# A change to a kernel

A Trainium2 kernel in Tile for eight cores. Each change is traced through the code before it is run; then its result is given, and at the end why.

## The reference

~~~python
import jax, jax.numpy as jnp
from jax import lax
import numpy as np
D_MODEL = 2048
BATCH = 1
SEQ = 256
DEPTH = 2
PLE_DIM = 256
N_MIXERS = 2
RET_HEADS = 8
RET_QK_DIM = D_MODEL // RET_HEADS
RET_V_DIM = 2 * D_MODEL // RET_HEADS
RET_PROJ = 2 * RET_HEADS * RET_QK_DIM + 2 * RET_HEADS * RET_V_DIM
RET_CHUNK = 128
ROPE_BASE = 10000.0
POOL_WIDTH = 2 * D_MODEL
POOL_WINDOWS = (2, 4, 8, 16)
POOL_GROUPS = len(POOL_WINDOWS)
POOL_GROUP_DIM = POOL_WIDTH // POOL_GROUPS
N_RET_LAYERS = (DEPTH + 1) // 2
N_POOL_LAYERS = DEPTH // 2
NORM_EPS = 1e-6
GN_EPS = 1e-5
kernel_name = "retnet_pool_interleaved_hybrid"
def rms_norm(x, gain):
    x32 = x.astype(jnp.float32)
    y = x32 * lax.rsqrt(jnp.mean(x32 * x32, axis=-1, keepdims=True) + NORM_EPS)
    return (y * gain.astype(jnp.float32)).astype(x.dtype)
def rotate_pairs(x, cos, sin):
    xr = x.reshape(x.shape[:-1] + (x.shape[-1] // 2, 2))
    x0, x1 = xr[..., 0], xr[..., 1]
    out = jnp.stack([x0 * cos - x1 * sin, x1 * cos + x0 * sin], axis=-1)
    return out.reshape(x.shape)
def retention_branch(xn, w_in, w_out):
    b, s, _ = xn.shape
    h, dk, dv, c = RET_HEADS, RET_QK_DIM, RET_V_DIM, RET_CHUNK
    n = s // c
    f32 = jnp.float32
    q, k, v, g = jnp.split(xn @ w_in, [h * dk, 2 * h * dk, 2 * h * dk + h * dv], axis=-1)
    q = q.reshape(b, s, h, dk).astype(f32)
    k = k.reshape(b, s, h, dk).astype(f32)
    v = v.reshape(b, s, h, dv).astype(f32)
    pos = jnp.arange(s, dtype=f32)
    freq = ROPE_BASE ** (-jnp.linspace(0.0, 1.0, dk // 2, dtype=f32))
    ang = pos[:, None] * freq[None, :]
    cos = jnp.cos(ang)[None, :, None, :]
    sin = jnp.sin(ang)[None, :, None, :]
    q = rotate_pairs(q, cos, sin)
    k = rotate_pairs(k, cos, sin) * (dk ** -0.5)
    log_gamma = jnp.log1p(-(2.0 ** (-5.0 - jnp.arange(h, dtype=f32))))
    idx = jnp.arange(c, dtype=f32)
    diff = idx[:, None] - idx[None, :]
    inner_decay = jnp.where(diff[None] >= 0,
                            jnp.exp(jnp.maximum(diff, 0.0)[None] * log_gamma[:, None, None]),
                            0.0)
    q_decay = jnp.exp((idx + 1.0)[:, None] * log_gamma[None, :])
    k_decay = jnp.exp((c - 1.0 - idx)[:, None] * log_gamma[None, :])
    chunk_decay = jnp.exp(c * log_gamma)
    qc = q.reshape(b, n, c, h, dk)
    kc = k.reshape(b, n, c, h, dk)
    vc = v.reshape(b, n, c, h, dv)
    scores = jnp.einsum('bnihd,bnjhd->bnhij', qc, kc) * inner_decay
    y_inner = jnp.einsum('bnhij,bnjhv->bnihv', scores, vc)
    def step(state, inp):
        q_n, k_n, v_n = inp
        y = jnp.einsum('bihd,bhdv->bihv', q_n, state) * q_decay[None, :, :, None]
        state = state * chunk_decay[None, :, None, None] + jnp.einsum(
            'bjhd,bjhv->bhdv', k_n * k_decay[None, :, :, None], v_n)
        return state, y
    state0 = jnp.zeros((b, h, dk, dv), f32)
    _, y_cross = lax.scan(step, state0, (jnp.moveaxis(qc, 1, 0), jnp.moveaxis(kc, 1, 0),
                                         jnp.moveaxis(vc, 1, 0)))
    y = (y_inner + jnp.moveaxis(y_cross, 0, 1)).reshape(b, s, h, dv)
    mu = jnp.mean(y, axis=-1, keepdims=True)
    var = jnp.mean(jnp.square(y - mu), axis=-1, keepdims=True)
    y = ((y - mu) * lax.rsqrt(var + GN_EPS)).reshape(b, s, h * dv).astype(xn.dtype)
    return (jax.nn.silu(g) * y) @ w_out
def pool_branch(xn, w_in, w_group, scale, w_out):
    b, s, _ = xn.shape
    u, g = jnp.split(xn @ w_in, 2, axis=-1)
    u32 = u.astype(jnp.float32)
    csum = jnp.cumsum(u32, axis=1)
    t = jnp.arange(s)
    outs = []
    for gi, w in enumerate(POOL_WINDOWS):
        lo, hi = gi * POOL_GROUP_DIM, (gi + 1) * POOL_GROUP_DIM
        c_g = csum[..., lo:hi]
        c_lag = jnp.pad(c_g, ((0, 0), (w, 0), (0, 0)))[:, :s]
        cnt = jnp.minimum(t + 1, w).astype(jnp.float32)[None, :, None]
        outs.append((c_g - c_lag) / cnt - u32[..., lo:hi])
    d = jnp.stack(outs, axis=2).astype(xn.dtype)
    mixed = jnp.einsum('bsgc,gce->bsge', d, w_group).reshape(b, s, POOL_WIDTH) * scale
    return (mixed * jax.nn.silu(g)) @ w_out
def setup_float32(seed: int = 0) -> dict:
    key = jax.random.key(0)
    ks = jax.random.split(key, 16)
    nrm = jax.random.normal
    f32 = jnp.float32
    x = nrm(ks[0], (BATCH, SEQ, D_MODEL), f32)
    p = nrm(ks[1], (DEPTH, BATCH, SEQ, PLE_DIM), f32)
    ret_norm = 1.0 + 0.02 * nrm(ks[2], (N_RET_LAYERS, D_MODEL), f32)
    ret_w_in = nrm(ks[3], (N_RET_LAYERS, D_MODEL, RET_PROJ), f32) * D_MODEL ** -0.5
    ret_w_out = nrm(ks[4], (N_RET_LAYERS, RET_HEADS * RET_V_DIM, D_MODEL), f32) * (RET_HEADS * RET_V_DIM) ** -0.5
    pool_norm = 1.0 + 0.02 * nrm(ks[5], (N_POOL_LAYERS, D_MODEL), f32)
    pool_w_in = nrm(ks[6], (N_POOL_LAYERS, D_MODEL, 2 * POOL_WIDTH), f32) * D_MODEL ** -0.5
    pool_w_group = nrm(ks[7], (N_POOL_LAYERS, POOL_GROUPS, POOL_GROUP_DIM, POOL_GROUP_DIM), f32) * POOL_GROUP_DIM ** -0.5
    pool_scale = 1.0 + 0.1 * nrm(ks[8], (N_POOL_LAYERS, POOL_WIDTH), f32)
    pool_w_out = nrm(ks[9], (N_POOL_LAYERS, POOL_WIDTH, D_MODEL), f32) * POOL_WIDTH ** -0.5
    ple_norm = 1.0 + 0.02 * nrm(ks[10], (DEPTH, D_MODEL), f32)
    ple_w_gate = nrm(ks[11], (DEPTH, D_MODEL, D_MODEL), f32) * D_MODEL ** -0.5
    ple_w_proj = nrm(ks[12], (DEPTH, PLE_DIM, D_MODEL), f32) * PLE_DIM ** -0.5
    final_norm = 1.0 + 0.02 * nrm(ks[13], (D_MODEL,), f32)
    return {"x": x, "p": p, "ret_norm": ret_norm, "ret_w_in": ret_w_in, "ret_w_out": ret_w_out,
            "pool_norm": pool_norm, "pool_w_in": pool_w_in, "pool_w_group": pool_w_group,
            "pool_scale": pool_scale, "pool_w_out": pool_w_out, "ple_norm": ple_norm,
            "ple_w_gate": ple_w_gate, "ple_w_proj": ple_w_proj, "final_norm": final_norm}
def reference_float32(x, p, ret_norm, ret_w_in, ret_w_out, pool_norm, pool_w_in, pool_w_group,
              pool_scale, pool_w_out, ple_norm, ple_w_gate, ple_w_proj, final_norm):
    h = x
    for i in range(DEPTH):
        j = i // N_MIXERS
        if i % N_MIXERS == 0:
            h = h + retention_branch(rms_norm(h, ret_norm[j]), ret_w_in[j], ret_w_out[j])
        else:
            h = h + pool_branch(rms_norm(h, pool_norm[j]), pool_w_in[j], pool_w_group[j],
                                pool_scale[j], pool_w_out[j])
        gate = jax.nn.sigmoid(rms_norm(h, ple_norm[i]) @ ple_w_gate[i])
        h = h + gate * (p[i] @ ple_w_proj[i])
    return rms_norm(h, final_norm)
_drawn_inputs = setup_float32
def setup_float32(seed=0):
    import zlib
    import numpy as np
    out = dict(_drawn_inputs(seed))
    spreads = {}
    factors = {'ret_norm': 2.847, 'pool_norm': 5.36, 'ple_norm': 50.847, 'final_norm': 7.686}
    for name, (base, spread) in spreads.items():
        noise = np.random.default_rng([zlib.crc32(name.encode()), seed]).standard_normal(out[name].shape)
        drawn = base * np.exp(spread * noise) if base else spread * noise
        out[name] = __import__('jax').numpy.asarray(drawn.astype(out[name].dtype))
    for name, factor in factors.items():
        out[name] = (out[name] * factor).astype(out[name].dtype)
    return out
def setup_inputs():
    return {k: jnp.asarray(v).astype(jnp.bfloat16) for k, v in setup_float32(0).items()}
def reference(**inputs):
    out = reference_float32(**{k: v.astype(jnp.float32) for k, v in inputs.items()})
    return jax.tree.map(lambda v: v.astype(jnp.bfloat16), out)
~~~

## The kernel

This version passes the check below.

~~~python
import numpy as np
import ml_dtypes
import concourse.bass as bass
import concourse.tile as tile
from concourse import mybir
from concourse.libnrt import ArmIdentity
from concourse.replica_groups import get_dma_mask_from_physical
BF = mybir.dt.bfloat16
F32 = mybir.dt.float32
ALU = mybir.AluOpType
ACTF = mybir.ActivationFunctionType
P = 128
D = 2048
S = 256
DK = 256
DV = 512
HEADS = 8
NEPS = 1e-6
GEPS = 1e-5
WINDOWS = (2, 4, 8, 16)
DEPTH = 4
ALL8 = ("core_a", "core_b", "hbm")
GROUPS = [list(range(8))]
ARMS = [ArmIdentity(i, n=128) for i in range(128)]
LOG = {a.logical: i for i, a in enumerate(ARMS)}
PAS = {a.logical: a.pa for a in ARMS}
def input_shard_spec():
    return {
        "ret_w_out": (None, None, ALL8),
        "pool_norm": (None, ALL8),
        "pool_w_group": (None, ("core_a", "core_b"), None, "hbm"),
        "pool_scale": (None, ALL8),
        "pool_w_out": (None, None, ALL8),
        "ple_norm": (None, ALL8),
        "ple_w_gate": (None, None, ALL8),
        "ple_w_proj": (None, None, ALL8),
        "final_norm": (ALL8,),
    }
def _rope_tables():
    freq = 10000.0 ** (-np.linspace(0.0, 1.0, DK // 2, dtype=np.float32))
    ang = freq.astype(np.float32)[:, None] * np.arange(S, dtype=np.float32)[None, :]
    cs = np.stack([np.cos(ang.astype(np.float64)), np.sin(ang.astype(np.float64))], axis=1)
    return np.ascontiguousarray(cs.astype(ml_dtypes.bfloat16))
def _core_tables():
    lg = np.log1p(-(2.0 ** (-5.0 - np.arange(HEADS, dtype=np.float64))))
    s = np.arange(P)[:, None]
    t = np.arange(P)[None, :]
    d0 = (t - s).astype(np.float64)
    out = np.zeros((HEADS, P, 416), np.float64)
    for r in range(HEADS):
        w = WINDOWS[r // 2]
        inside = (s <= t) & (s > t - w)
        eye = np.eye(P)
        out[r, :, 0:128] = np.where(d0 >= 0, np.exp(np.maximum(d0, 0) * lg[r]), 0.0) * DK ** -0.5
        out[r, :, 128:256] = np.exp((d0 + P) * lg[r]) * DK ** -0.5
        out[r, :, 256:384] = inside / w - eye
        out[r, :, 384:400] = (inside / np.minimum(t + 1, w) - eye)[:, 0:16]
        out[r, :, 400:416] = ((s > t + P - w) / w)[:, 0:16]
    return np.ascontiguousarray(out.astype(ml_dtypes.bfloat16))
class Stream:
    def __init__(self):
        self.now = 0.0
        self.jobs = []
        self.n = 0
    def later(self, delay, fn):
        self.n += 1
        self.jobs.append((self.now + delay, self.n, fn))
        self.jobs.sort()
    def step(self, ns):
        self.now += ns
        while self.jobs and self.jobs[0][0] <= self.now:
            self.jobs.pop(0)[2]()
    def flush(self):
        while self.jobs:
            t, _, fn = self.jobs.pop(0)
            self.now = max(self.now, t)
            fn()
def kernel(tc, ins, outs):
    nc = tc.nc
    out = outs[0]
    rope_c = nc.inline_tensor(_rope_tables(), name="rope_c")
    core_c = nc.inline_tensor(_core_tables(), name="core_c")
    ET = mybir.EngineType
    with (
        tc.sbuf_pool(name="sb", bufs=1) as sb,
        tc.psum_pool(name="ps", bufs=1) as ps,
        tc.manual_schedule(engines={ET.PE, ET.SP, ET.Activation, ET.DVE, ET.Pool}),
    ):
        def T(shape, dt=BF, name=None, tag=None, bufs=1):
            return sb.tile(shape, dt, name=name, tag=tag or name, bufs=bufs)
        mmn = [0]
        def mmps(shape):
            mmn[0] += 1
            return ps.tile(shape, F32, name=f"mm{mmn[0]}", tag="mm", bufs=5)
        def tpps(shape):
            mmn[0] += 1
            return ps.tile(shape, BF, name=f"tp{mmn[0]}", tag="tp", bufs=3)
        st = Stream()
        def mm(o, l, r, start, stop):
            nc.tensor.matmul(o, l, r, start=start, stop=stop)
            st.step(r.free_size() / 1.95 if hasattr(r, "free_size") else 130)
        zr = [[T([P, 8, 256], name=f"zr{h}{e}") for e in range(2)] for h in range(2)]
        hr = [[[T([P, 8, 65], F32, name=f"hr{x}{h}{c}") for c in range(2)] for h in range(2)] for x in range(2)]
        hr += hr
        z2r = zr
        dr = [T([P, 512], name=f"dr{h}") for h in range(2)]
        shared = [t[:] for a in zr for t in a]
        shared += [t[:] for x in hr[:2] for a in x for t in a] + [t[:] for t in dr]
        flight = []
        waiting = []
        SYNC = mybir.DependencyInfo(mybir.DependencyClass.Sync, mybir.DependencyReason.DATA)
        def hold(event):
            waiting.append([event, None])
        def event(name, inst):
            for w in waiting:
                if w[0] == name:
                    tc.add_manual_dep(w[1].ins, inst.ins.name, SYNC, reason="exchange first")
        def ld(o, i, gated=True, eng=None):
            ins_ = (eng or nc.sync).dma_start(out=o, in_=i)
            if gated and len(flight) >= DEPTH:
                tc.add_manual_dep(ins_.ins, flight[-DEPTH].ins.name, SYNC, reason="queue depth")
            for w in waiting:
                if w[1] is None:
                    w[1] = ins_
            if gated is not None:
                flight.append(ins_)
        xx = T([P, 2, 4096], name="xx")
        xs = xx[:, 0, :].rearrange("p (h d) -> p h d", h=2)
        xT = xx[:, 1, :].rearrange("p (j s) -> p j s", s=S)
        xv = ins["x"][0].rearrange("(h p) d -> p h d", p=P)
        wz = T([P, 512], name="wz")
        nc.vector.memset(wz[:], 0.0)
        onesq = T([P, P], name="onesq")
        nc.vector.memset(onesq[:], 1.0)
        mhalf = T([P, 1], F32, name="mhalf")
        nc.vector.memset(mhalf[:], -0.5)
        ident = T([P, P], name="ident")
        nc.gpsimd.affine_select(out=ident[:], in_=onesq[:], pattern=[[-1, P]], compare_op=ALU.is_equal,
                                fill=0.0, base=0, channel_multiplier=1)
        def ldx(c0, c1):
            ld(xs[:, :, c0 * 128:c1 * 128], xv[:, :, c0 * 128:c1 * 128], False)
        ldx(0, 4)
        gst = T([16, P], name="gst")
        ld(gst[:], ins["ret_norm"][0].rearrange("(j p) -> j p", p=P), False)
        ldx(4, 8)
        pid = nc.sync.partition_id()
        hb = pid % 2
        pidp = nc.gpsimd.partition_id()
        pida = nc.scalar.partition_id()
        wq = T([P, 16, 256], name="wq")
        wk = T([P, 16, 256], name="wk")
        wv = T([P, 16, 512], name="wv")
        wg = T([P, 16, 512], name="wg")
        win = ins["ret_w_in"][0].rearrange("(j p) c -> p j c", p=P)
        def ldqk(j0, j1, eng, me, gated):
            js = slice(j0, j1)
            ld(wq[:, js, :], win[:, js, bass.ds(me * 256, 256)], gated, eng)
            ld(wk[:, js, :], win[:, js, bass.ds(me * 256 + 2048, 256)], gated, eng)
        ldqk(0, 2, nc.scalar, pida, False)
        ldqk(2, 4, nc.scalar, pida, False)
        for j0, j1 in ((4, 6), (6, 8), (8, 12), (12, 16)):
            if j0 >= 8:
                ldx(j0, j1)
            ldqk(j0, j1, nc.sync, pid, False)
        rope = T([P, 2, S], name="rope")
        ld(rope[:], rope_c[:, :, :])
        gst2 = T([10, P], name="gst2")
        fgr = T([1, 256], name="fgr")
        small = [(gst2[0:2, :], ins["pool_norm"][0].rearrange("(j p) -> j p", p=P)),
                 (gst2[2:6, :], ins["ple_norm"].rearrange("i (j p) -> (i j) p", p=P)),
                 (gst2[6:10, :], ins["pool_scale"][0].rearrange("(j p) -> j p", p=P)),
                 (fgr[:], ins["final_norm"][:].rearrange("(o c) -> o c", o=1))]
        def ld512(w, src, off, n=16):
            for q in range(n // 2):
                js = slice(q * 2, q * 2 + 2)
                ld(w[:, js, :], src[:, js, bass.ds(off, 512)])
                if q >= 2 and small:
                    ld(*small.pop(0), None, nc.gpsimd)
        def ldwo(w, src, ev):
            sv = src.rearrange("(r e i p) c -> e i p r c", e=2, i=2, p=P)
            for e in range(2):
                for i in range(2):
                    for q in range(2):
                        if (e, i, q) in ev:
                            hold(ev[e, i, q])
                        ld(w[:, e, i * 8 + q * 4:i * 8 + q * 4 + 4, :], sv[e, i, :, q * 4:q * 4 + 4])
        def ldgt(w, src, k, ev=None):
            sv = src.rearrange("(r k p) c -> k p r c", k=2, p=P)
            for q in range(2):
                if q == 1 and ev:
                    hold(ev)
                ld(w[:, k, q * 4:q * 4 + 4, :], sv[k, :, q * 4:q * 4 + 4, :])
        ld512(wv, win, pid * 512 + 4096)
        tab = T([P, 416], name="tab")
        ld(tab[:], core_c[:, :, :][bass.ds(pid, 1)].rearrange("o p f -> p (o f)"))
        decay = tab[:, 0:256].rearrange("p (t i) -> p t i", t=2)
        poolm = [tab[:, 256:384], T([P, P], name="poolm"), tab[:, 400:416]]
        nc.gpsimd.tensor_copy(poolm[1][:, 16:128], tab[:, 272:384])
        nc.gpsimd.tensor_copy(poolm[1][:, 0:16], tab[:, 384:400])
        ld512(wg, win, pid * 512 + 8192)
        wo = T([P, 2, 16, 256], name="wo")
        ldwo(wo, ins["ret_w_out"][0], {(1, 1, 0): "z00"})
        xo = T([P, 2, 256], name="xo")
        nc.gpsimd.tensor_copy(xo[:], xs[:, :, bass.ds(pidp * 256, 256)])
        wgt = [T([P, 2, 8, 256], name="wgt0"), None]
        pl = T([P, 2, 2, 256], name="pl")
        wpr = T([P, 2, 2, 256], name="wpr")
        def ldpl(i):
            ld(pl[:, i], ins["p"][i, 0].rearrange("(h p) c -> p h c", p=P), None)
            ld(wpr[:, i], ins["ple_w_proj"][i].rearrange("(j p) c -> p j c", p=P), None)
        hold("z01")
        ldgt(wgt[0], ins["ple_w_gate"][0], 0)
        ldpl(0)
        hold("z11")
        ldgt(wgt[0], ins["ple_w_gate"][0], 1)
        wpu = wpg = wgr = wo2 = None
        with tc.collective(replica_groups=GROUPS, shared_outs=shared, sems=21) as cc:
            semi = [0]
            joint = {}
            def bcast(dst, src, pair=None):
                if pair in joint:
                    sem, inc0, dst0 = joint.pop(pair)
                else:
                    sem, inc0, dst0 = cc.sems[semi[0]], 0, []
                    semi[0] += 1
                inc = cc.remote_dma_broadcast_einops(dst, src, remote_sem=sem, repeat="R p f -> S p R f")
                if pair is not None and not dst0:
                    joint[pair] = (sem, inc, [dst])
                else:
                    cc.wait_inc(sem, inc0 + inc, acquire=dst0 + [dst])
            def pairx(dst, src):
                sem = cc.sems[semi[0]]
                semi[0] += 1
                for arm in tc.SwitchCoreId([mybir.EngineType.Pool], n=128):
                    to = PAS[arm.logical ^ 1]
                    mask = get_dma_mask_from_physical(LOG[arm.logical], LOG[arm.logical ^ 1])
                    cc.remote_dma(dst, src, remote_sem=sem, pid=to.pnc, routing_id=to.rid, dma_engine_mask=mask)
                cc.wait_inc(sem, bin(mask).count("1"), acquire=[dst])
            def rms(ss, name):
                r = T([P, 1], F32, name=name)
                nc.gpsimd.tensor_tensor(r[:], ss, mhalf[:], ALU.pow)
                return r
            wps = mmps([P, 512])
            for i in range(6):
                mm(wps[:], wz[:, 0:128], wz[:], True, True)
            gain = T([P, 32], F32, name="gain")
            gps = tpps([P, 16])
            nc.tensor.transpose(gps[:], gst[:], ident[0:16, 0:16])
            nc.vector.tensor_copy(gain[:, 0:16], gps[:])
            g_pool = [gain[:, 16 + c:17 + c] for c in range(2)]
            g_ple = [[gain[:, 18 + 2 * i + c:19 + 2 * i + c] for c in range(2)] for i in range(2)]
            fgn = T([P, 256], F32, name="fgn")
            def late_gains():
                gp2 = tpps([P, 10])
                nc.tensor.transpose(gp2[:], gst2[:], ident[0:10, 0:10])
                nc.vector.tensor_copy(gain[:, 16:26], gp2[:])
                fps = mmps([P, 256])
                nc.tensor.matmul(fps[:], onesq[0:1, :], fgr[:], start=True, stop=True)
                nc.scalar.copy(fgn[:], fps[:])
            def xtrans(q):
                tp = tpps([P, 2, S])
                for jj in range(2):
                    j = q * 2 + jj
                    for h in range(2):
                        nc.tensor.transpose(tp[:, jj, h * 128:(h + 1) * 128], xs[:, h, j * 128:(j + 1) * 128], ident[:])
                for jj in range(2):
                    j = q * 2 + jj
                    if q % 2 == 0:
                        nc.vector.tensor_scalar(xT[:, j, :], tp[:, jj, :], gain[:, j:j + 1], None, ALU.mult)
                    else:
                        nc.scalar.activation(xT[:, j, :], tp[:, jj, :], ACTF.Copy, scale=gain[:, j:j + 1])
            qps = mmps([P, 2, S])
            kps = mmps([P, 2, S])
            def qk(q):
                for j in range(q * 2, q * 2 + 2):
                    for w, pt in ((wq, qps), (wk, kps)):
                        wt = w[:, j, :].rearrange("p (m t) -> p t m", t=2)
                        for e in range(2):
                            nc.tensor.matmul(pt[:, e, :], wt[:, e, :], xT[:, j, :], start=(j == 0 and e == 0), stop=(j == 15 and e == 1), skip_group_check=True)
                            st.step(131)
            junk = T([P, 512], name="junk")
            ssx = [T([P, 4], F32, name=f"ssx{h}") for h in range(2)]
            def squares(q):
                for h in range(2):
                    nc.scalar.activation(junk[:], xs[:, h, q * 512:(q + 1) * 512], ACTF.Square, scale=D ** -0.5, accum_out=ssx[h][:, q:q + 1])
            xtrans(0)
            xtrans(1)
            for q in range(8):
                qk(q)
                if q < 6:
                    xtrans(q + 2)
                if q in (1, 3, 5, 7):
                    squares(q // 2)
            rot = []
            for nm, pt in (("q", qps), ("k", kps)):
                a = T([P, 2, S], F32, name="rota", tag="t2k", bufs=3)
                b = T([P, 2, S], F32, name="rotb", tag="t2k", bufs=3)
                o = T([P, 2, S], name=f"rot{nm}")
                nc.vector.tensor_tensor(a[:], pt[:], rope[:, 0:1, :].to_broadcast([P, 2, S]), ALU.mult)
                nc.vector.tensor_tensor(b[:], pt[:], rope[:, 1:2, :].to_broadcast([P, 2, S]), ALU.mult)
                nc.vector.tensor_tensor(o[:, 0, :], a[:, 0, :], b[:, 1, :], ALU.subtract)
                nc.vector.tensor_tensor(o[:, 1, :], a[:, 1, :], b[:, 0, :], ALU.add)
                rot.append(o)
            qr, kr = rot
            rx = []
            for h in range(2):
                s1 = T([P, 1], F32, name=f"s1x{h}")
                jx = T([P, 2], F32, name=f"jx{h}")
                nc.vector.scalar_tensor_tensor(jx[:], ssx[h][:, 0:2], NEPS / 2, ssx[h][:, 2:4], ALU.add, ALU.add, accum_out=s1[:])
                rx.append(rms(s1[:], f"rx{h}"))
            vt = []
            def vproj():
                pv = [mmps([P, 512]) for h in range(2)]
                for j in range(16):
                    for h in range(2):
                        mm(pv[h][:], xT[:, j, h * 128:(h + 1) * 128], wv[:, j, :], j == 0, j == 15)
                for h in range(2):
                    v = T([P, 512], name=f"v{h}")
                    nc.scalar.activation(v[:], pv[h][:], ACTF.Copy, scale=rx[h][:])
                    vt.append(v)
            sct = {}
            def scores(h):
                p = mmps([P, h + 1, P])
                for jb in range(h + 1):
                    for e in range(2):
                        mm(p[:, jb, :], kr[:, e, jb * 128:(jb + 1) * 128], qr[:, e, h * 128:(h + 1) * 128], e == 0, e == 1)
                for jb in range(h + 1):
                    t = T([P, P], name=f"sc{h}{jb}")
                    nc.vector.scalar_tensor_tensor(t[:], p[:, jb, :], rx[jb][:], decay[:, h - jb, :], ALU.mult, ALU.mult)
                    sct[h, jb] = t
            yn = {}
            norms = {}
            powers = {}
            def yproj(h):
                p = mmps([P, 512])
                for jb in range(h + 1):
                    mm(p[:], sct[h, jb][:], vt[jb][:], jb == 0, jb == h)
                stt = T([P, 6], F32, name=f"bst{h}")
                nc.vector.bn_stats(stt[:], p[:])
                mv = T([P, 2], F32, name=f"mv{h}")
                nc.vector.bn_aggr(mv[:], stt[:])
                r2 = T([P, 1], F32, name=f"r2{h}")
                nc.vector.tensor_tensor(r2[:], rx[h][:], rx[h][:], ALU.mult)
                vv = T([P, 1], F32, name=f"vv{h}")
                nc.vector.tensor_scalar(vv[:], mv[:, 1:2], r2[:], GEPS, ALU.mult, ALU.add)
                powers[h] = lambda: nc.gpsimd.tensor_tensor(vv[:], vv[:], mhalf[:], ALU.pow)
                if h == 0:
                    powers[h]()
                y = T([P, 512], name=f"yn{h}")
                yn[h] = y
                def norm(e):
                    es = slice(e * 256, e * 256 + 256)
                    if e == 0:
                        nc.vector.tensor_tensor(vv[:], vv[:], rx[h][:], ALU.mult)
                    nc.vector.tensor_scalar(y[:, es], p[:, es], mv[:, 0:1], vv[:], ALU.subtract, ALU.mult)
                norms[h] = norm
            zt = {}
            def gsilu(h, e, p, r, dst):
                es = slice(e * 256, e * 256 + 256)
                sg = T([P, 256], F32, name="sg", tag="t2k", bufs=3)
                nc.scalar.activation(sg[:], p[:], ACTF.Sigmoid, scale=r[:])
                nc.vector.scalar_tensor_tensor(dst[:, es], p[:], r[:], sg[:], ALU.mult, ALU.mult)
            def sendz(src, e, dst, nm, col=None):
                zp = T([P, 256], name=nm)
                tp = tpps([P, 256])
                for i in range(2):
                    nc.tensor.transpose(tp[:, i * 128:(i + 1) * 128], src[:, (2 * e + i) * 128:(2 * e + i + 1) * 128], ident[:])
                for i in range(2) if col is not None else range(1):
                    cs = slice(i * 128, i * 128 + 128) if col is not None else slice(0, 256)
                    sc_ = gain[:, col + 2 * e + i:col + 2 * e + i + 1] if col is not None else 1.0
                    if e == 0 and col is not None:
                        last = nc.vector.tensor_scalar(zp[:, cs], tp[:, cs], sc_, None, ALU.mult)
                    else:
                        last = nc.scalar.activation(zp[:, cs], tp[:, cs], ACTF.Copy, scale=sc_)
                event(nm.replace("zp", "z") if col is None else nm, last)
                bcast(dst[:], zp[:])
            def gproj(h):
                G = T([P, 512], name=f"Ga{h}", tag=f"G{h}")
                z = T([P, 512], name=f"z{h}")
                for e in range(2):
                    es = slice(e * 256, e * 256 + 256)
                    p = mmps([P, 256])
                    for j in range(16):
                        mm(p[:], xT[:, j, h * 128:(h + 1) * 128], wg[:, j, es], j == 0, j == 15)
                    gsilu(h, e, p, rx[h], G)
                    nc.vector.tensor_tensor(z[:, es], yn[h][:, es], G[:, es], ALU.mult)
                    st.later(2300 if h + e == 0 else 1600, lambda e=e: sendz(z, e, zr[h][e], f"zp{h}{e}"))
            def late_loads():
                nonlocal wpu, wpg, wgr, wo2
                wpu = T([P, 16, 512], name="wpu", tag="xx")
                wpg = T([P, 16, 512], name="wpg", tag="wg")
                pin = ins["pool_w_in"][0].rearrange("(r k p) c -> k p r c", k=2, p=P)
                for q in range(8):
                    ev = {0: "h001", 2: "h011", 4: "h100", 6: "h101"}.get(q)
                    if ev:
                        hold(ev)
                    k, r = q // 4, (q % 4) * 2
                    ld(wpu[:, 2 * q:2 * q + 2, :], pin[k][:, r:r + 2, bass.ds(pid * 512, 512)])
                wgr = T([P, 8, 512], name="wgr", tag="wk")
                wgv = ins["pool_w_group"][0, 0]
                for q in range(4):
                    off = hb * 512 + q * 256 if q < 2 else 512 - hb * 512 + (q - 2) * 256
                    ld(wgr[:, 2 * q:2 * q + 2, :], wgv[bass.ds(off, 256), :].rearrange("(j p) c -> p j c", p=P))
                for e in range(2):
                    for q in range(4):
                        k, r = q // 2, (q % 2) * 4
                        ld(wpg[:, 4 * q:4 * q + 4, e * 256:e * 256 + 256], pin[k][:, r:r + 4, bass.ds(pid * 512 + 4096 + e * 256, 256)])
                wo2 = T([P, 2, 16, 256], name="wo2", tag="wv")
                ldwo(wo2, ins["pool_w_out"][0], {(0, 1, 1): "z2p00", (1, 1, 0): "z2p01"})
                wgt[1] = T([P, 2, 8, 256], name="wgt1", tag="wq")
                hold("z2p10")
                ldpl(1)
                hold("z2p11")
                ldgt(wgt[1], ins["ple_w_gate"][1], 0)
                ldgt(wgt[1], ins["ple_w_gate"][1], 1, "h201")
            st.later(5500, lambda: scores(0))
            st.later(5500, lambda: scores(1))
            st.later(7000, late_gains)
            vproj()
            st.later(900, lambda: yproj(0))
            st.later(1400, lambda: norms[0](0))
            st.later(3100, lambda: norms[0](1))
            st.later(3300, lambda: yproj(1))
            st.later(5300, lambda: powers[1]())
            st.later(5900, lambda: norms[1](0))
            st.later(6000, lambda: norms[1](1))
            gproj(0)
            gproj(1)
            late_loads()
            pp = {}
            pT = {}
            def pp_t(i):
                for h in range(2):
                    tp = tpps([P, 256])
                    for c in range(2):
                        nc.tensor.transpose(tp[:, c * 128:(c + 1) * 128], pl[:, i, h, c * 128:(c + 1) * 128], ident[:])
                        st.step(66)
                    pT[i, h] = T([P, 256], name=f"pT{i}{h}")
                    nc.scalar.copy(pT[i, h][:], tp[:])
            def pp_m(i):
                for h in range(2):
                    pm = mmps([P, 256])
                    for c in range(2):
                        mm(pm[:], pT[i, h][:, c * 128:(c + 1) * 128], wpr[:, i, c, :], c == 0, c == 1)
                    t = T([P, 256], F32, name=f"pp{i}{h}")
                    nc.scalar.copy(t[:], pm[:])
                    pp[i, h] = t
            hcur = {}
            for h in range(2):
                hcur[h] = xo[:, h, :]
            def finish(x, h, c, hb_, gcol, wait):
                pay = T([P, 65], F32, name=f"pay{x}{h}{c}")
                jk = T([P, 128], name="jk", bufs=2)
                nc.scalar.activation(jk[:], hb_[:], ACTF.Square, scale=D ** -0.5, accum_out=pay[:, 64:65])
                def go():
                    tp = tpps([P, 128])
                    event(f"h{x}{h}{c}", nc.tensor.transpose(tp[:], hb_[:], ident[:]))
                    nc.vector.tensor_scalar(pay[:, 0:64].bitcast(BF), tp[:], gcol, None, ALU.mult)
                    bcast(hr[x][h][c][:], pay[:], (x, h) if x + h != 1 else None)
                st.later(wait, go)
            def outproj(x, h, zz, w, gcols):
                hn = T([P, 256], F32, name=f"h{x}{h}")
                pc = [mmps([P, 128]) for c in range(2)]
                for e in range(2):
                    for c in range(2):
                        cs = slice(c * 128, c * 128 + 128)
                        for i in range(2):
                            for r in range(8):
                                mm(pc[c][:], zz[h][e][:, r, i * 128:(i + 1) * 128], w[:, e, i * 8 + r, cs],
                                   e == 0 and r == 0 and i == 0, e == 1 and r == 7 and i == 1)
                        if e == 1:
                            hb_ = T([P, 128], name=f"hb{x}{h}{c}")
                            nc.vector.tensor_tensor(hb_[:], pc[c][:], hcur[h][:, cs], ALU.add)
                            finish(x, h, c, hb_, gcols[c], 700)
                            nc.vector.tensor_tensor(hn[:, cs], pc[c][:], hcur[h][:, cs], ALU.add)
                hcur[h] = hn[:]
            def rstd_of(x, h):
                a = hr[x][h][0][:, :, 64:65]
                b = hr[x][h][1][:, :, 64:65]
                j8 = T([P, 8, 1], F32, name=f"j8{x}{h}")
                s1 = T([P, 1], F32, name=f"sr{x}{h}")
                nc.vector.scalar_tensor_tensor(j8[:], a, NEPS / 8, b, ALU.add, ALU.add, accum_out=s1[:])
                return rms(s1[:], f"rr{x}{h}")
            rst = {}
            last = []
            def gate(i, h, x, xn, gcols):
                hn = T([P, 256], F32, name=f"hg{x}{h}")
                old = hcur[h]
                cs = [slice(c * 128, c * 128 + 128) for c in range(2)]
                pcs = {}
                def part(c, k):
                    if k == 0:
                        pcs[c] = mmps([P, 128])
                    for rr in range(8):
                        mm(pcs[c][:], hr[x][h][k][:, rr, 0:64].bitcast(BF), wgt[i][:, k, rr, cs[c]], k == 0 and rr == 0, k == 1 and rr == 7)
                def half(c):
                    pc = pcs[c]
                    if h == 0 and c == 0:
                        rst[x, 0] = rstd_of(x, 0)
                    sg = T([P, 128], F32, name="sgg", bufs=4)
                    hb_ = T([P, 128], name=f"hbg{x}{h}{c}") if xn is not None else None
                    res = hn[:, cs[c]] if xn is None else hb_[:]
                    pay = T([P, 65], F32, name=f"pay{'f' if xn is None else xn}{h}{c}")
                    jk = T([P, 128], name="jk", bufs=2)
                    nc.scalar.activation(sg[:], pc[:], ACTF.Sigmoid, scale=rst[x, h][:])
                    def close():
                        nc.scalar.activation(jk[:], res, ACTF.Square, scale=D ** -0.5, accum_out=pay[:, 64:65])
                        if xn is None:
                            bcast(hr[3][h][c][:], pay[:], (3, h))
                    def mul():
                        nc.vector.tensor_tensor(sg[:], sg[:], pp[i, h][:, cs[c]], ALU.mult)
                    def add():
                        nc.vector.tensor_tensor(res, sg[:], old[:, cs[c]], ALU.add)
                        if h == 0 and c == 0:
                            rst[x, 1] = rstd_of(x, 1)
                    def put():
                        nc.vector.tensor_tensor(pay[:, 0:64].bitcast(BF), res, fgn[:, cs[c]], ALU.mult)
                    def go():
                        tp = tpps([P, 128])
                        event(f"h{xn}{h}{c}", nc.tensor.transpose(tp[:], hb_[:], ident[:]))
                        nc.vector.tensor_scalar(pay[:, 0:64].bitcast(BF), tp[:], gcols[c], None, ALU.mult)
                        bcast(hr[xn][h][c][:], pay[:])
                    def keep():
                        nc.vector.tensor_tensor(hn[:, cs[c]], sg[:], old[:, cs[c]], ALU.add)
                    if xn is not None:
                        st.later(300, lambda: (mul(), add()))
                        st.later(900, close)
                        st.later(1350, go)
                        st.later(2900, keep)
                    else:
                        while last:
                            last.pop(0)()
                        mul()
                        add()
                        put()
                        last.append(close)
                        if h + c == 2:
                            last.pop()()
                    if xn is None and h + c == 2:
                        nc.scalar.activation(junk[:, 0:1], onesq[:, 0:1], ACTF.Sqrt)
                if i == 1 and h == 0:
                    part(0, 0)
                    part(1, 0)
                    part(0, 1)
                    half(0)
                    part(1, 1)
                    half(1)
                else:
                    for c in range(2):
                        part(c, 0)
                        part(c, 1)
                        half(c)
                hcur[h] = hn[:]
            outproj(0, 0, zr, wo, g_ple[0])
            pp_t(0)
            outproj(0, 1, zr, wo, g_ple[0])
            pp_m(0)
            gate(0, 0, 0, 1, g_pool)
            gate(0, 1, 0, 1, g_pool)
            ub = {}
            G2 = {}
            rb = {}
            dT = {}
            rp = {}
            def uproj(h):
                p = mmps([P, 512])
                n = 0
                for k in range(2):
                    for r in range(8):
                        mm(p[:], hr[1][h][k][:, r, 0:64].bitcast(BF), wpu[:, 8 * k + r, :], n == 0, n == 15)
                        n += 1
                rp[h] = rstd_of(1, h)
                u = T([P, 512], name=f"u{h}", tag=f"yn{h}")
                nc.scalar.activation(u[:], p[:], ACTF.Copy, scale=rp[h][:])
                ub[h] = u
                def pool():
                    q = mmps([P, 4, P])
                    for ct in range(4):
                        cs = slice(ct * 128, ct * 128 + 128)
                        if h == 0:
                            mm(q[:, ct, :], ub[0][:, cs], poolm[1][:], True, True)
                        else:
                            nc.tensor.matmul(q[:, ct, :], ub[1][:, cs], poolm[0], start=True, stop=False, skip_group_check=True)
                            nc.tensor.matmul(q[:, ct, 0:16], ub[0][:, cs], poolm[2], start=False, stop=True, skip_group_check=True)
                            st.step(100)
                    d = T([P, 512], name=f"dT{h}", tag=f"v{h}")
                    nc.vector.tensor_copy(d[:], q[:].rearrange("p a b -> p (a b)"))
                    dT[h] = d
                    pairx(dr[h][:], d[:])
                st.later(900, pool)
                dg = [T([P, P], name=f"dg{h}{k}") for k in range(2)]
                nc.vector.tensor_scalar(dg[0][:], ident[:], rp[h][:], None, ALU.mult)
                nc.vector.scalar_tensor_tensor(dg[1][:], ident[:], rp[h][:], dg[0][:], ALU.mult, ALU.subtract)
                def spread():
                    q = mmps([P, P])
                    for k in range(2):
                        mm(q[:], onesq[:], dg[k][:], k == 0, k == 1)
                    rb[h] = T([P, 1, P], F32, name=f"rb{h}")
                    nc.scalar.copy(rb[h][:], q[:].rearrange("p (o s) -> p o s", o=1))
                st.later(2600, spread)
            def g2proj(h, e):
                p = mmps([P, 2, P])
                for i in range(2):
                    cs = slice((2 * e + i) * 128, (2 * e + i) * 128 + 128)
                    n = 0
                    for k in range(2):
                        for r in range(8):
                            mm(p[:, i, :], wpg[:, 8 * k + r, cs], hr[1][h][k][:, r, 0:64].bitcast(BF), n == 0, n == 15)
                            n += 1
                t = T([P, 2, P], F32, name="gt", bufs=3)
                sg = T([P, 2, P], F32, name="gs", bufs=3)
                nc.vector.tensor_tensor(t[:], p[:], rb[h][:].to_broadcast([P, 2, P]), ALU.mult)
                nc.scalar.activation(sg[:], t[:], ACTF.Sigmoid)
                G2[h, e] = (t, sg)
            mixed = {}
            def mix_mm(h, e):
                pm = mmps([P, 2, P])
                for i in range(2):
                    cs = slice((2 * e + i) * 128, (2 * e + i) * 128 + 128)
                    for kt in range(8):
                        src = (dT[h] if kt < 4 else dr[h])
                        mm(pm[:, i, :], wgr[:, kt, cs], src[:, (kt % 4) * 128:(kt % 4) * 128 + 128], kt == 0, kt == 7)
                mx = T([P, 2, P], F32, name=f"mx{h}{e}")
                for i in range(2):
                    nc.scalar.activation(mx[:, i, :], pm[:, i, :], ACTF.Copy, scale=gain[:, 22 + 2 * e + i:23 + 2 * e + i])
                mixed[h, e] = mx
            def mix_out(h, e):
                t, sg = G2[h, e]
                zp = T([P, 2, P], name=f"z2p{h}{e}")
                nc.vector.tensor_tensor(t[:], t[:], sg[:], ALU.mult)
                event(f"z2p{h}{e}", nc.vector.tensor_tensor(zp[:], t[:], mixed[h, e][:], ALU.mult))
                bcast(z2r[h][e][:], zp[:].rearrange("p i s -> p (i s)"))
            uproj(0)
            uproj(1)
            mix_mm(0, 0)
            mix_mm(0, 1)
            g2proj(0, 0)
            mix_out(0, 0)
            g2proj(1, 0)
            g2proj(0, 1)
            mix_out(0, 1)
            g2proj(1, 1)
            for e in range(2):
                mix_mm(1, e)
                mix_out(1, e)
            outproj(2, 0, z2r, wo2, g_ple[1])
            pp_t(1)
            outproj(2, 1, z2r, wo2, g_ple[1])
            pp_m(1)
            gate(1, 0, 2, None, None)
            gate(1, 1, 2, None, None)
            st.flush()
        ofa = T([P, 2, 2048], name="ofa", tag="wgt0")
        ofs = [ofa[:, h, :].rearrange("p (r c f) -> p r c f", r=8, c=2) for h in range(2)]
        rf = [T([P, 1], F32, name=f"rf{h}") for h in range(2)]
        def ssum(h):
            a = hr[3][h][0][:, :, 64:65]
            b = hr[3][h][1][:, :, 64:65]
            j8 = T([P, 8, 1], F32, name=f"j8f{h}")
            s1 = T([P, 1], F32, name=f"srf{h}")
            nc.vector.scalar_tensor_tensor(j8[:], a, NEPS / 8, b, ALU.add, ALU.add, accum_out=s1[:])
            return s1
        def sc(h, c, r0, r1, eng=None):
            dst, src = ofs[h][:, r0:r1, c, :], hr[3][h][c][:, r0:r1, 0:64].bitcast(BF)
            if eng is nc.scalar:
                nc.scalar.activation(dst, src, ACTF.Copy, scale=rf[h][:])
            else:
                nc.vector.tensor_scalar(dst, src, rf[h][:], None, ALU.mult)
        def put(h, r0, r1):
            nc.sync.dma_start(out=out[0, h * 128:(h + 1) * 128, r0 * 256:r1 * 256], in_=ofa[:, h, r0 * 256:r1 * 256])
        nc.gpsimd.tensor_tensor(rf[0][:], ssum(0)[:], mhalf[:], ALU.pow)
        sc(0, 1, 5, 8, nc.scalar)
        for r0, r1 in ((0, 2), (2, 5)):
            sc(0, 0, r0, r1)
            sc(0, 1, r0, r1)
            put(0, r0, r1)
        nc.scalar.activation(rf[1][:], ssum(1)[:], ACTF.Sqrt)
        sc(0, 0, 5, 8)
        put(0, 5, 8)
        nc.vector.reciprocal(rf[1][:], rf[1][:])
        for r0, r1 in ((0, 2), (2, 5), (5, 8)):
            sc(1, 0, r0, r1)
            sc(1, 1, r0, r1)
            put(1, r0, r1)
~~~

## The check

Each version is built for the chip and then run in the instruction-level simulator with its race detector on. The run must end, and the outputs must be finite and agree with the reference within bounds. A version can fail by a data race, a semaphore race, a deadlock, NaN or inf, wrong values, a read of memory that it has not written, or a refusal by the build. The simulator fills memory that was never written with NaN and refuses most reads of bytes that still belong to an earlier tile. Tile gives a tile its slot at its first write; tiles of one tag take their slots in the order in which the code first writes them, while other ready work may be reordered; a deadlock over slots is found when the kernel is built. The race detector takes semaphore waits and drains, with what follows from them, as order. Queue order serves between TensorE's matmuls and transposes, except in the row-tile case below; on another engine it does not order a compute instruction's write after an earlier compute instruction's read, whatever the distance. It also counts as data races, when nothing orders them, two engines on one PSUM bank and 32-partition quadrant, reads included; two matmuls from different row tiles of one tiling mode into one bank and quadrant; and two Pool instructions in which different Q7 cores both read or both write the same 16 partitions, the cores being counted from each operand's start partition. A wait on an engine's compute instruction covers its earlier compute instructions. Most reads of SBUF or PSUM bytes last written under another tensor's name are refused, padding included.

## Change 1, to the kernel above

~~~diff
--- before.py
+++ after.py
@@ -36,11 +36,11 @@
         "ple_w_proj": (None, None, ALL8),
         "final_norm": (ALL8,),
     }
-def _rope_tables():
-    freq = 10000.0 ** (-np.linspace(0.0, 1.0, DK // 2, dtype=np.float32))
-    ang = freq.astype(np.float32)[:, None] * np.arange(S, dtype=np.float32)[None, :]
-    cs = np.stack([np.cos(ang.astype(np.float64)), np.sin(ang.astype(np.float64))], axis=1)
-    return np.ascontiguousarray(cs.astype(ml_dtypes.bfloat16))
+def _rope_table():
+    freq = (10000.0 ** (-np.linspace(0.0, 1.0, DK // 2, dtype=np.float32))).astype(np.float32).astype(np.float64)[:, None]
+    step = np.arange(16, dtype=np.float64)[None, :]
+    c, f = freq * step * 16, freq * step
+    return np.concatenate([np.cos(c), np.sin(c), np.cos(f), np.sin(f)], axis=1).astype(np.float32)
 def _core_tables():
     lg = np.log1p(-(2.0 ** (-5.0 - np.arange(HEADS, dtype=np.float64))))
     s = np.arange(P)[:, None]
@@ -56,7 +56,9 @@
         out[r, :, 256:384] = inside / w - eye
         out[r, :, 384:400] = (inside / np.minimum(t + 1, w) - eye)[:, 0:16]
         out[r, :, 400:416] = ((s > t + P - w) / w)[:, 0:16]
-    return np.ascontiguousarray(out.astype(ml_dtypes.bfloat16))
+    pairs = np.ascontiguousarray(out.astype(ml_dtypes.bfloat16)).view(np.float32)
+    words = np.broadcast_to(_rope_table()[None], (HEADS, P, 64))
+    return np.ascontiguousarray(np.concatenate([pairs, words], axis=2))
 class Stream:
     def __init__(self):
         self.now = 0.0
@@ -78,7 +80,6 @@
 def kernel(tc, ins, outs):
     nc = tc.nc
     out = outs[0]
-    rope_c = nc.inline_tensor(_rope_tables(), name="rope_c")
     core_c = nc.inline_tensor(_core_tables(), name="core_c")
     ET = mybir.EngineType
     with (
@@ -162,8 +163,29 @@
             if j0 >= 8:
                 ldx(j0, j1)
             ldqk(j0, j1, nc.sync, pid, False)
-        rope = T([P, 2, S], name="rope")
-        ld(rope[:], rope_c[:, :, :])
+            if j0 == 8:
+                tabw = T([P, 272], F32, name="tab")
+                tab = tabw[:, 0:208].bitcast(BF)
+                ld(tabw[:], core_c[:, :, :][bass.ds(pid, 1)].rearrange("o p f -> p (o f)"), False)
+        decay = tab[:, 0:256].rearrange("p (t i) -> p t i", t=2)
+        poolm = [tab[:, 256:384], T([P, P], name="poolm"), tab[:, 400:416]]
+        nc.gpsimd.tensor_copy(poolm[1][:, 16:128], tab[:, 272:384])
+        nc.gpsimd.tensor_copy(poolm[1][:, 0:16], tab[:, 384:400])
+        rt = tabw[:, 208:272]
+        rope = T([P, 2, S], F32, name="rope")
+        rtmp = T([P, S], F32, name="rtmp")
+        def steps(k, coarse):
+            v = rt[:, k * 16:k * 16 + 16]
+            v = v.rearrange("p (a o) -> p a o", o=1) if coarse else v.rearrange("p (o b) -> p o b", o=1)
+            return v.to_broadcast([P, 16, 16])
+        def rope_fill():
+            tv = rtmp[:].rearrange("p (a b) -> p a b", a=16)
+            for t, (k0, k1, op) in enumerate(((0, 1, ALU.subtract), (1, 0, ALU.add))):
+                rv = rope[:, t, :].rearrange("p (a b) -> p a b", a=16)
+                nc.gpsimd.tensor_tensor(rv, steps(k0, True), steps(2, False), ALU.mult)
+                nc.gpsimd.tensor_tensor(tv, steps(k1, True), steps(3, False), ALU.mult)
+                nc.gpsimd.tensor_tensor(rv, rv, tv, op)
+        rope_fill()
         gst2 = T([10, P], name="gst2")
         fgr = T([1, 256], name="fgr")
         small = [(gst2[0:2, :], ins["pool_norm"][0].rearrange("(j p) -> j p", p=P)),
@@ -191,12 +213,6 @@
                     hold(ev)
                 ld(w[:, k, q * 4:q * 4 + 4, :], sv[k, :, q * 4:q * 4 + 4, :])
         ld512(wv, win, pid * 512 + 4096)
-        tab = T([P, 416], name="tab")
-        ld(tab[:], core_c[:, :, :][bass.ds(pid, 1)].rearrange("o p f -> p (o f)"))
-        decay = tab[:, 0:256].rearrange("p (t i) -> p t i", t=2)
-        poolm = [tab[:, 256:384], T([P, P], name="poolm"), tab[:, 400:416]]
-        nc.gpsimd.tensor_copy(poolm[1][:, 16:128], tab[:, 272:384])
-        nc.gpsimd.tensor_copy(poolm[1][:, 0:16], tab[:, 384:400])
         ld512(wg, win, pid * 512 + 8192)
         wo = T([P, 2, 16, 256], name="wo")
         ldwo(wo, ins["ret_w_out"][0], {(1, 1, 0): "z00"})
~~~

### Trace

1. Hunks in order.
 - `_rope_tables` (bf16 [128,2,256]) becomes `_rope_table`, fp32 [128,64].
 - `_core_tables` returns fp32 [8,128,272]: 208 words holding bf16 pairs, plus 64 rope words.
 - The DRAM constant `rope_c` goes.
 - The `rope` load goes. In the load loop at `j0 == 8` a tile `tabw` ([P,272] F32, tag "tab") is loaded with `gated=False`, and `tab` becomes a bf16 view of it. `decay` and `poolm`, with their two Pool copies, move up. `rope` becomes F32, `rtmp` is new, and `rope_fill` adds six Pool instructions.
 - The old `tab` load and its followers after `ld512(wv, ...)` go.
 - No PSUM tag and no collective semaphore is touched.

2. Host shapes. `freq` is [128,1] and `step` is [1,16], so `c` and `f` are [128,16]. Four of them concatenated on axis 1 give [128,64]. `out` in bf16 is [8,128,416], contiguous; viewed as float32 its last axis is 416·2/4 = 208. `words` is [8,128,64], and the concatenation on axis 2 gives 272, the width of `tabw`. Can a bf16 pair form a NaN word? That needs exponent bits all ones in the upper half, which means an inf or NaN bf16 value; every table entry is finite. A zero upper half with a nonzero lower half is an fp32 subnormal, but source and destination of the DMA are both F32, so there is no cast and the bits move unchanged.

3. The view. `tabw[:, 0:208].bitcast(BF)` is [P,416]. Columns 0:256 are `decay`, 256:384 is `poolm[0]`, 400:416 is `poolm[2]`, and the copies read 272:384 and 384:400: the same columns that `_core_tables` fills. The rope words begin at word 208, so bf16 column 415 is the last of the view and nothing overlaps. The form matches `pay[:, 0:64].bitcast(BF)`, a bf16 view of part of an F32 row. Dim 0 still steps one row of the tensor, and the byte offsets 512 and 800 are multiples of 2. The bytes are written and read under one tile, "tab".

4. Rope arithmetic. `steps(k, True)` is [P,16,1] broadcast on the last dim, so element (a,b) gives column a; `steps(k, False)` gives column b. Output column is 16a+b. For t=0: cos(c)·cos(f), then sin(c)·sin(f), subtracted: cos(c+f). For t=1: `k0`=1 and `k1`=0 give sin(c)·cos(f) + cos(c)·sin(f): sin(c+f). First column: a=b=0 gives 1 and 0. Middle column 37: a=2, b=5, angle freq·(32+5). Last column 255: a=15, b=15, freq·(240+15). Slot t of `rope` is cos at 0 and sin at 1, which is what `rope[:, 0:1, :]` and `rope[:, 1:2, :]` expect. The product is float64 on the host where the reference rounds the angle to fp32; near 255 that is about 1e-5 rad, and `rope` is no longer rounded to bf16, so the error shrinks.

5. Is `rope` fully written before DVE reads it? The three Pool instructions of t=0 cover 16×16 = 256 columns of row 0, and t=1 covers row 1. `rtmp` is written in full by the second instruction of each trip before the third reads it. The `a[:]` and `b[:]` multiplies on DVE depend on the final Pool writes of `rope`, and Tile turns that dependency into a semaphore wait.

6. Pool neighbours. The Trainium skill says Pool program order does not hold the Q7 cores back from one another. Here every operand starts at partition 0 over 128 partitions, so core k serves its own 16 partitions in each instruction and no two cores share any. What of the third instruction of t=0 reading `rtmp` and the second of t=1 overwriting it? That write after read on one engine needs a real wait under the detector. Both go through the tile `rtmp`, whose access history Tile tracks for WAR as for RAW, and it emits the waits; nothing here sits in a critical section. The in-place `tensor_tensor(rv, rv, tv, op)` uses an identical pattern for input and output, element by element.

7. Legality. The new Pool operands are all SBUF and fp32, with three-dimensional patterns and zero-step reads, so no PSUM is touched. On DVE the rope multiply takes one PSUM input (`pt`) and one SBUF input, now fp32, with an fp32 output, so the rule of at most one PSUM tensor holds. Start quadrants are all 0.

8. Load queue. With `gated=False` the tab load waits on no `flight` entry but is appended, since False is not None. After the loop the tail of `flight` is tab, `ldx(12,16)`, wq(12,16), wk(12,16). The first `wv` load therefore waits on `flight[-4]`, the tab load, issued earlier on the same SP queue; the second waits on the x load. Every target is an earlier issue. The removed rope and old tab loads carried only depth waits; their consumers now wait for the new load. The first `hold` comes in `ldwo`, later, so no held load changes identity. `pid` is defined before the loop, and tab exists because the loop meets `j0 == 8` once.

9. Can Pool now block? Its order is `affine_select`, the two `poolm` copies, six rope instructions, the `small` DMAs, the `xo` copy, then the rms and exchange work. The copies wait for an SP load whose queue predecessors wait on nothing from Pool. DVE waits on `rope` after its transposes' copies, and Pool needs no DVE result before `rms`, apart from the initial memset of `onesq`. No cycle forms. Remote exchange order is unaltered: the exchange code, its semaphores and the holds, which only delay loads, did not change.

10. Space. Before: rope 1024 + tab 832. After: 2048 + 1088 + `rtmp` 1024, a growth of 2304 bytes per partition. A sum of the printed tiles gives about 195,300 bytes before and 197,600 after, against roughly 208 KiB (212,992). The margin is near 15 KB, which also absorbs the padding of small tiles.

11. Weighing. The riskiest new access is the rewrite of `rtmp` in the second trip while the first trip's combine may still read it, closed by Tile's WAR tracking of `rtmp`. Next is the bf16 view of F32 words, closed by the column count 208·2 = 416. No fault was met on any printed line, so the forecast is a pass.

Verdict before the run: it passes the check (chance of passing: 88 in 100).

### Result

The version passed the check.

## Why change 1 passed

A near version produced NaN or inf:

~~~text
concourse.bass_interp.WorkerFailure: Worker process crashed during simulation: 1 (exit code 1), 2 (exit code 1), 3 (exit code 1), 4 (exit code 1), 5 (exit code 1), 6 (exit code 1), 7 (exit code 1), 8 (exit code 1)
Worker 1 raised bass_rust.NonfiniteError: core_c has 409 nan elements, 0.5873736213235294%
(The other workers' errors are in this exception's `raised`, and on stderr.)
~~~

From that version to this one:

~~~diff
--- before.py
+++ after.py
@@ -57,7 +57,7 @@
         out[r, :, 384:400] = (inside / np.minimum(t + 1, w) - eye)[:, 0:16]
         out[r, :, 400:416] = ((s > t + P - w) / w)[:, 0:16]
-    words = np.ascontiguousarray(_rope_table()).view(ml_dtypes.bfloat16)
-    words = np.broadcast_to(words[None], (HEADS, P, 128))
-    return np.ascontiguousarray(np.concatenate([out.astype(ml_dtypes.bfloat16), words], axis=2))
+    pairs = np.ascontiguousarray(out.astype(ml_dtypes.bfloat16)).view(np.float32)
+    words = np.broadcast_to(_rope_table()[None], (HEADS, P, 64))
+    return np.ascontiguousarray(np.concatenate([pairs, words], axis=2))
 class Stream:
     def __init__(self):
@@ -165,11 +165,12 @@
             ldqk(j0, j1, nc.sync, pid, False)
             if j0 == 8:
-                tab = T([P, 544], name="tab")
-                ld(tab[:], core_c[:, :, :][bass.ds(pid, 1)].rearrange("o p f -> p (o f)"), False)
+                tabw = T([P, 272], F32, name="tab")
+                tab = tabw[:, 0:208].bitcast(BF)
+                ld(tabw[:], core_c[:, :, :][bass.ds(pid, 1)].rearrange("o p f -> p (o f)"), False)
         decay = tab[:, 0:256].rearrange("p (t i) -> p t i", t=2)
         poolm = [tab[:, 256:384], T([P, P], name="poolm"), tab[:, 400:416]]
         nc.gpsimd.tensor_copy(poolm[1][:, 16:128], tab[:, 272:384])
         nc.gpsimd.tensor_copy(poolm[1][:, 0:16], tab[:, 384:400])
-        rt = tab[:, 416:544].bitcast(F32)
+        rt = tabw[:, 208:272]
         rope = T([P, 2, S], F32, name="rope")
         rtmp = T([P, S], F32, name="rtmp")
~~~

The easiest place to break is the packing of bf16 tables and fp32 rope words into one DRAM constant. The near version viewed `_rope_table()` as bf16 and loaded a bf16 `tab` of [P, 544]. The low half of an fp32 word is arbitrary mantissa bits, and read as bf16 it can have an all-ones exponent. The message says this: "core_c has 409 nan elements, 0.5873736213235294%". 409 divided by 128·544 = 69,632 is that percentage, so the count is over one core's slice, likely at the load, before `rt` was bitcast back to F32.

The deciding rule is that finiteness is judged in the dtype of the view through which an operand is read; the load reads `core_c` with no bitcast, so there it is the declared dtype. Here `pairs = ... .view(np.float32)` and `tabw = T([P, 272], F32, name="tab")` make both sides F32. A pair of bf16 values becomes an fp32 NaN or inf only if the upper bf16 has an all-ones exponent, and every table entry is finite; the rope words are themselves finite fp32. The bf16 reads go through `tabw[:, 0:208].bitcast(BF)`, where 208·2 = 416 columns hold exactly the old tables, and `rt = tabw[:, 208:272]` needs no view. The near version's NaN values would have been bit patterns only; its effect on a chip was not run.

The trace in hindsight. The forecast was right. Step 2 decided it: it asked whether a bf16 pair can form a NaN word and closed that with the finite entries and the F32 source and destination. Step 3 closed the view with 416 columns. Step 11 ranked the `rtmp` rewrite as riskiest; the near run instead points to the dtype view, which the trace placed second. The recounted growth is 1024 + 256 + 1024 = 2304 bytes, and the queue tail in step 8 agrees with the loop. The pass settles the Pool ordering on `rtmp` and the space total for this checker; a run on the chip was not run.

To carry over. When a change packs tables of two dtypes into one constant, check the dtype of the view through which the load and each later instruction read it, and whether every element read is finite under that dtype: the low half of an fp32 word can be a bf16 NaN, while a pair of finite bf16 values is a finite fp32 word.
